# A change to a kernel

A Trainium2 kernel in Tile. Each change is traced through the code before it is run; then its result is given, and at the end why.

## The inputs

From the reference program:

~~~python
D_MODEL = 2048
BATCH = 1
SEQ = 256
DEPTH = 4
GRID_W = 64
CTX_LEN = 256
N_MIXERS = 3
D_BRANCH = D_MODEL
NORM_EPS = 1e-6
FOURIER_GROUPS = 8
HEAD_DIM = 64
N_HEADS = D_BRANCH // HEAD_DIM
N_KV_HEADS = 4
GQA_GROUP = N_HEADS // N_KV_HEADS
WINDOW = 128
BLOCK = 128
BAND = 3 * BLOCK
ROPE_BASE = 10000.0
ATTN_SCALE = HEAD_DIM ** -0.5
NEG_INF = -1e30
ATTN_IN = (N_HEADS + 2 * N_KV_HEADS) * HEAD_DIM + D_BRANCH
CONV_WIDTH = 31
N_FOURIER_LAYERS = (DEPTH + 2) // 3
N_ATTN_LAYERS = (DEPTH + 1) // 3
N_CONV_LAYERS = DEPTH // 3
kernel_name = 'hybrid_fourier_window_conformer_dit'
_drawn_inputs = setup_inputs
def setup_inputs(seed: int = 0) -> dict:
    key = jax.random.key(seed)
    ks = jax.random.split(key, 20)
    f32 = jnp.float32
    def nrm(k, shape, s):
        return jax.random.normal(k, shape, f32) * s
    d, e = D_MODEL, D_BRANCH
    return {
        'x': nrm(ks[0], (BATCH, SEQ, d), 1.0),
        'c': nrm(ks[1], (BATCH, d), 1.0),
        'ctx': nrm(ks[2], (BATCH, CTX_LEN, d), 1.0),
        'c_ctx': nrm(ks[3], (d,), 1.0),
        'norm_g': 1.0 + nrm(ks[4], (DEPTH, d), 0.05),
        'ada_w': nrm(ks[5], (DEPTH, d, 3 * d), 0.5 * d ** -0.5),
        'ada_b': nrm(ks[6], (DEPTH, 3 * d), 0.02),
        'four_w_in': nrm(ks[7], (N_FOURIER_LAYERS, d, 2 * e), d ** -0.5),
        'four_w_out': nrm(ks[8], (N_FOURIER_LAYERS, e, d), e ** -0.5),
        'attn_w_in': nrm(ks[9], (N_ATTN_LAYERS, d, ATTN_IN), d ** -0.5),
        'attn_sink': nrm(ks[10], (N_ATTN_LAYERS, N_HEADS), 0.5),
        'attn_w_out': nrm(ks[11], (N_ATTN_LAYERS, e, d), e ** -0.5),
        'conv_w_in': nrm(ks[12], (N_CONV_LAYERS, d, 3 * e), d ** -0.5),
        'conv_dw_w': nrm(ks[13], (N_CONV_LAYERS, CONV_WIDTH, e), CONV_WIDTH ** -0.5),
        'conv_dw_b': nrm(ks[14], (N_CONV_LAYERS, e), 0.02),
        'conv_ln_g': 1.0 + nrm(ks[15], (N_CONV_LAYERS, e), 0.05),
        'conv_ln_b': nrm(ks[16], (N_CONV_LAYERS, e), 0.02),
        'conv_w_out': nrm(ks[17], (N_CONV_LAYERS, e, d), e ** -0.5),
        'final_g': 1.0 + nrm(ks[18], (d,), 0.05),
    }
def setup_inputs(seed=0):
    import zlib
    import numpy as np
    out = dict(_drawn_inputs(seed))
    spreads = {}
    factors = {'ctx': 4.026,
     'norm_g': 3.09,
     'ada_b': 2.86,
     'attn_sink': 64.0,
     'conv_dw_b': 8.0,
     'conv_ln_g': 7.604,
     'conv_ln_b': 25.312}
    for name, (base, spread) in spreads.items():
        noise = np.random.default_rng([zlib.crc32(name.encode()), seed]).standard_normal(out[name].shape)
        drawn = base * np.exp(spread * noise) if base else spread * noise
        out[name] = __import__('jax').numpy.asarray(drawn.astype(out[name].dtype))
    for name, factor in factors.items():
        out[name] = (out[name] * factor).astype(out[name].dtype)
    return out
~~~

## The kernel

This version passes the check below. Parts that the changes do not touch are left out, as marked.

~~~python
import math
from contextlib import ExitStack
import numpy as np
import concourse.bass as bass
import concourse.tile as tile
from concourse import mybir
from concourse.masks import make_identity
from concourse._compat import with_exitstack
F32 = mybir.dt.float32
F32R = mybir.dt.float32r
BF16 = mybir.dt.bfloat16
AF = mybir.ActivationFunctionType
ALU = mybir.AluOpType
AX = mybir.AxisListType
PSUM = bass.MemoryType.PSUM
P = 128
D = 2048
KT = D // P
EPS = 1e-6
TAPS = 31
# ... lines 21 to 30 stand in the diff
SV = 26
SV1 = 28
SV2 = 22
LASTK = 1
WI = 5
OWN = 1
BS = 3
BS3 = 0
JZ = 8
A0Z = 2
PB1 = 0
# ... lines 42 to 49 stand in the diff
RP = 300
RP2 = 0
FH = 300
FJ = 3
FK = 0
NS1 = 2
TZ = 3
AWB = 4
RB = 4
# ... lines 59 to 64 stand in the diff
               conv_dw_b, conv_ln_g, conv_ln_b, conv_w_out, final_g, dft, rope, maskc, out):
    nc = tc.nc
    mm = nc.tensor.matmul
    cp = ctx.enter_context(tc.tile_pool(name="cp", bufs=1))
    wp = ctx.enter_context(tc.tile_pool(name="wp", bufs=1))
    ps_rs = ctx.enter_context(tc.tile_pool(name="ps_rs", bufs=1, space=PSUM))
    def rs_bank(n="rsb"):
        return ps_rs.tile([P, 512], F32, tag="rs", name=nm(n))
    def pool(st, name, space=None):
        kw = {} if space is None else {"space": space}
        return st.enter_context(tc.tile_pool(name=name, bufs=1, reuse_waits="tile", **kw))
    uid = [0]
    def nm(s):
        uid[0] += 1
        return f"{s}_{uid[0]}"
    def tmp(shape=(P, 512), dt=F32):
        return wp.tile(list(shape), dt, tag="tmp", bufs=TB, name=nm("tmp"))
    ident = cp.tile([P, P], F32, name="ident")
    make_identity(nc, ident)
    ones = cp.tile([P, P], F32, name="ones")
    nc.vector.memset(ones[:], 1.0)
    eps_t = cp.tile([P, 1], F32, name="eps_t")
    nc.vector.memset(eps_t[:], EPS)
    sel = cp.tile([P, 2], F32, name="sel")
    for o in range(2):
        nc.vector.tensor_reduce(sel[:, o:o + 1], ident[:, o:o + 97:32], axis=AX.X, op=ALU.add)
    sel8 = cp.tile([P, 8], F32, name="sel8")
    nc.vector.tensor_copy(sel8[:].rearrange("p (g o) -> p g o", g=4),
                          ident[:].rearrange("p (g r) -> p g r", g=4)[:, :, 0:2])
    one0 = cp.tile([P, 32], F32, name="one0")
    nc.gpsimd.memset(one0[:], 0.0)
    nc.gpsimd.memset(one0[:, 0:1], 1.0)
    csil = cp.tile([P, KT, 2], F32, name="csil")
    csil0 = cp.tile([P, 4, 32], F32, tag="csil0", name="csil0")
    nc.gpsimd.memset(csil0[:], 0.0)
    adabT = cp.tile([P, 192], F32, name="adabT")
    ngT = cp.tile([P, 64], F32, name="ngT")
    colT = cp.tile([P, 64], F32, name="colT")
    modc = [cp.tile([P, 48, 2 if l < 2 else 1], F32, name=f"modc{l}") for l in range(4)]
    def rows_T(dst, srcs, q=nc.scalar):
        n = sum(s.shape[0] for s in srcs)
        t = tmp((P, P))
        o = 0
        for s in srcs:
            q.dma_start(t[o:o + s.shape[0], :], s)
            o += s.shape[0]
        pt = rs_bank("rt")
        nc.tensor.transpose(pt[:, :n], t[:n, :], ident[:n, :n])
        if dst is not None:
            nc.vector.tensor_copy(dst, pt[:, :n])
        return pt
    def w_rows(w, k0, c0, n=2):
        return w[k0 * P:(k0 + n) * P, c0:c0 + 512].rearrange("(k p) c -> p k c", p=P)
    def w_pairs(w, g, c0):
        return w[g * 256:(g + 1) * 256, c0:c0 + 512].rearrange("(p e) c -> p e c", e=2)
    wbox = [None, None, 0, None, 0]
    every = [0, 0]
    def w_piece(src, deint=False, lo_eng=None, n=2, prio=SPLIT_PRIO):
        pl, nb = wbox[0], 2
        if wbox[3] is not None:
            wbox[4] += 1
            if wbox[4] % 3 == 1:
                pl, nb = wbox[3], 1
        raw = pl.tile([P, 2, 512], F32, tag="raw", bufs=nb, name=nm("raw"))
        if isinstance(src, list):
            for b, v in enumerate(src):
                nc.sync.dma_start(raw[:, :, b * 256:(b + 1) * 256], v)
        else:
            nc.sync.dma_start(raw[:, 0:n, :], src)
        pl, nb = wbox[0], 2
        if wbox[1] is not None:
            wbox[2] += 1
            if wbox[2] % 3 == 1:
                pl, nb = wbox[1], 1
        hi = pl.tile([P, 2, 512], F32R, tag="whi", bufs=nb, name=nm("whi"))
        lo = pl.tile([P, 2, 512], F32R, tag="wlo", bufs=nb, name=nm("wlo"))
        if deint:
            iv = raw[:, 0:n, :].rearrange("p k (g i e) -> p (k g) i e", g=2, e=2)
            hv = hi[:, 0:n, :].rearrange("p k (g e i) -> p (k g) i e", g=2, e=2)
            lv = lo[:, 0:n, :].rearrange("p k (g e i) -> p (k g) i e", g=2, e=2)
        else:
            iv, hv, lv = raw[:], hi[:], lo[:]
        eng = lo_eng or nc.vector
        if every[0] and lo_eng is None:
            every[1] += 1
            if every[1] % every[0] == 0:
                eng = nc.gpsimd
        with tc.high_priority(offset=prio):
            parts = n if eng is nc.vector else 1
            h = iv.shape[1] // parts
            for a in range(parts):
                c = slice(a * h, (a + 1) * h)
                nc.scalar.copy(hv[:, c], iv[:, c])
                eng.tensor_sub(lv[:, c], iv[:, c], hv[:, c].bitcast(F32))
        return hi, lo
    def gemm_T(outs, piece, rhs, kts, pump=None, span=(0, KT), n=2):
        for i, kt in enumerate(kts):
            whi, wlo = piece(kt)
            for ci, (o, first) in enumerate(outs):
                for k in range(n):
                    hh, hl = rhs(kt + k)
                    a, b = whi[:, k, ci * P:(ci + 1) * P], wlo[:, k, ci * P:(ci + 1) * P]
                    st = first and kt + k == span[0]
                    mm(o, a, hh, start=st, stop=False, skip_group_check=True)
                    mm(o, a, hl, start=False, stop=False, skip_group_check=True)
                    mm(o, b, hh, start=False, stop=kt + k == span[1] - 1, skip_group_check=True)
            if pump:
                pump()
    def outs4(banks):
        return [(b[:], True) for b in banks]
    def outs2(banks):
        return [(b[:, 256 * h:256 * h + 256], h == 0) for b in banks for h in range(2)]
    def gemm_N(accs, piece, lhs, kts, pump=None):
        for i, kt in enumerate(kts):
            whi, wlo = piece(kt)
            for m, acc in enumerate(accs):
                for k in range(2):
                    hh, hl = lhs(kt + k, m)
                    st = kt + k == 0
                    mm(acc[:], hh, whi[:, k, :], start=st, stop=False)
                    mm(acc[:], hh, wlo[:, k, :], start=False, stop=False)
                    mm(acc[:], hl, whi[:, k, :], start=False, stop=kt + k == KT - 1)
            if pump:
                pump()
    def ada_tiles(k, n, j, pl, pa):
        w = 2 * P * n
        for q in range(4):
            if j == 0 and q > 1:
                aw = wp.tile([P, D // 2], F32, tag="aw", bufs=AWB, name=nm("aw"))[:].rearrange("p (k c) -> p k c", k=4)
            else:
                aw = pl.tile([P, 4, 512], F32, tag="aw", bufs=2, name=nm("aw"))
            for i in range(2):
                c0 = (1 - i) * D + P * k
                nc.sync.dma_start(aw[:, :, i * P * n:(i + 1) * P * n],
                                  ada_w[0, q * 512:(q + 1) * 512, c0:c0 + P * n].rearrange("(k p) c -> p k c", p=P))
            for g in range(4):
                cs = csil[:, 4 * q + g, :] if q else csil0[:, g, :]
                mm(pa[32 * g:32 * g + cs.shape[-1], :w], cs, aw[:, g, :w],
# ... lines 203 to 205 left out
        with tc.high_priority(offset=FH if j < FJ else 0):
            a = tmp()
            nc.scalar.copy(a[:, :w], pa[:, :w])
            for i in range(2 * n):
                mm(pa[:, 2 * i:2 * i + 2], a[:, i * P:(i + 1) * P], sel[:], start=True, stop=True)
            for i, c0 in enumerate((16 + k, k)):
                dst = modc[0][:, c0:c0 + n, :]
                nc.vector.tensor_add(dst, pa[:, 2 * n * i:2 * n * (i + 1)].rearrange("p (k o) -> p k o", o=2),
                                     adabT[:, c0:c0 + n].unsqueeze(2).to_broadcast([P, n, 2]))
                if i == 0:
                    nc.vector.scalar_tensor_tensor(dst, dst, 1.0, ngT[:, k:k + n].unsqueeze(2).to_broadcast([P, n, 2]),
                                                   op0=ALU.add, op1=ALU.mult)
        yield
    def ada_group(l, s, st):
        pa = acc = None
        for kt in range(KT):
            aw = st.get(l, s, kt)
            if st.pe:
                fp = pa is None
# ... lines 225 to 232 stand in the diff
            else:
                cc = csil[:, kt, 0:1]
                fd = acc is None
                if fd:
                    acc = cp.tile([P, D], F32, tag="adacc", name=nm("adacc"))
                w = D // 2
                for i in range(2):
                    cs = slice(w * i, w * i + w)
                    if fd:
                        ins = nc.vector.tensor_scalar(acc[:, cs], aw[i][:], cc, None, op0=ALU.mult)
                    else:
                        ins = nc.vector.scalar_tensor_tensor(acc[:, cs], aw[i][:], cc, acc[:, cs],
                                                             op0=ALU.mult, op1=ALU.add)
                    if ada_v.behind is not None:
                        tc.add_manual_dep(ins.ins, ada_v.behind.ins.name,
                                          mybir.DependencyInfo(mybir.DependencyClass.NoSync, mybir.DependencyReason.DATA),
                                          reason="the start of a layer goes first")
                        ada_v.behind = None
            yield
        no = 2 if acc is None else 1
        if acc is not None:
            fp = pa is None
            if fp:
                pa = rs_bank("pa")
            for g in range(4):
                mm(pa[32 * g:32 * g + 32, :], one0[:], acc[:, 512 * g:512 * g + 512],
                   start=fp, stop=True, skip_group_check=True)
        a = tmp()
        nc.scalar.copy(a[:], pa[:])
        for j in range(4):
            mm(pa[:, 8 * j:8 * j + 8], a[:, j * P:(j + 1) * P], sel8[:], start=True, stop=True, skip_group_check=True)
        no = min(no, 2 if l < 2 else 1)
        dst = modc[l][:, 16 * s:16 * s + 16, 0:no]
        c0 = 48 * l + 16 * s
        for o in range(no):
            dv = modc[l][:, 16 * s:16 * s + 16, o].rearrange("p (g j) -> p g j", g=4)
            nc.vector.tensor_add(dv, pa[:, :32].rearrange("p (j g o) -> p g j o", g=4, o=2)[:, :, :, o],
                                 adabT[:, c0:c0 + 16].rearrange("p (g j) -> p g j", g=4))
        if s == 1:
            g = ngT[:, 16 * l:16 * l + 16].unsqueeze(2).to_broadcast([P, 16, no])
            nc.vector.scalar_tensor_tensor(dst, dst, 1.0, g, op0=ALU.add, op1=ALU.mult)
        yield
    psa_box = [None]
    class Stream:
# ... lines 277 to 280 left out
        def get(self, l, s, kt):
            aw = []
            for h in range(2):
                t = wp.tile([P, D // 2], F32, tag="aw", bufs=AWB, name=nm("aw"))
                c0 = s * D + h * (D // 2)
                nc.sync.dma_start(t[:], ada_w[l, kt * P:(kt + 1) * P, c0:c0 + D // 2])
# ... lines 287 to 291 left out
        def pump(self, k):
# ... lines 293 to 303 left out
        def plan(self, quarters, steps):
            self.rate = max(0.0, (4 * quarters - self.done) / steps)
            self.goal = 4 * quarters
        def step(self):
            if self.done < self.goal:
                self.pump(self.rate)
            elif self.open:
                self.close()
        def until(self, l, s):
            need = KT * (self.todo.index((l, s)) + 1)
            self.credit = 0.0
            self.pump(max(0, need - self.done))
            if self.done == need:
                self.close()
    ada_a = Stream(True, [(0, 2), (1, 0), (1, 1)])
    ada_v = Stream(False, [(1, 2)] + [(l, s) for l in (2, 3) for s in range(3)])
    def shift(l, kt, o):
        return modc[l][:, kt, o:o + 1]
    def scale(l, kt, o):
# ... lines 323 to 329 stand in the diff
        dg = tmp()
        nc.vector.tensor_scalar(dg[:, :P], ident[:], r[:, 0:1], None, op0=ALU.mult)
# ... lines 332 to 337 stand in the diff
        nc.scalar.copy(rs[:], pt[:, :256])
        return rs
    class Stats:
        def __init__(self, tag="ss", eng=None, late=False):
# ... lines 342 to 349 stand in the diff
            elif self.k:
                self.eng.tensor_add(self.ss[:], self.ss[:], dst[:, :256])
            self.k += 1
            if self.late:
                return
            if self.k == KT - LASTK:
                self.pt = rs_bank("pss")
                self.col(self.ss)
            elif self.k > KT - LASTK:
                self.col(dst)
        def flush(self):
            self.pt = rs_bank("pss")
            for i, t in enumerate([self.ss] + self.last):
                self.col(t, i == 0, i == len(self.last))
        def col(self, t, first=None, stop=None):
            first = self.k == KT - LASTK if first is None else first
            stop = self.k == KT if stop is None else stop
            for m in range(2):
                mm(self.pt[:, m:m + 1], t[:, m * P:(m + 1) * P], ones[:, 0:1],
# ... lines 369 to 376 stand in the diff
    built = [None]
    def build_h(xt, rs, l, kt, o, hh, hl):
        t = tmp()
        n = xt.shape[-1]
        nc.vector.scalar_tensor_tensor(t[:, :n], xt, scale(l, kt, o), rs, op0=ALU.mult, op1=ALU.mult)
        nc.scalar.activation(hh, t[:, :n], AF.Identity, bias=shift(l, kt, o), scale=1.0)
        built[0] = nc.vector.scalar_tensor_tensor(hl, t[:, :n], shift(l, kt, o), hh.bitcast(F32),
# ... lines 384 to 391 stand in the diff
            self.l, self.rs, self.done = l, None, 0
            t = cp.tile([P, 128], F32, tag="csil0", name=nm("sh"))
            self.sh, self.col = t[:, 0:2 * KT].rearrange("p (k r) -> p k r", r=2), t[:, 64:68]
            sv = modc[l][:, 0:16, 0]
# ... lines 396 to 402 stand in the diff
            nc.scalar.copy(hx[kt][:, :, 256:WX], self.sh[:, kt, :].unsqueeze(2).to_broadcast([P, 2, WX - 256]))
        def rhs(self, kt):
            return hx[kt][:, 0, :], hx[kt][:, 1, :]
        def norm(self, st):
            with tc.high_priority(offset=CH):
                st.flush()
                r = wp.tile([P, 4], F32, tag="rcol", bufs=2, name=nm("rcol"))
                nc.scalar.activation(r[:, :2], st.cols()[:, 0:2], AF.Sqrt, bias=eps_t[:], scale=1.0 / D)
                nc.vector.reciprocal(r[:, :2], r[:, :2])
                dg = tmp()
                nc.scalar.mul(dg[:, :P], ident[:], r[:, 0:1])
                nc.scalar.mul(dg[:, P:2 * P], ident[:], r[:, 1:2])
            yield
            with tc.high_priority(offset=CH):
                self.prs = rs_bank("prs")
                mm(self.prs[:, :256], ones[:], dg[:, :256], start=True, stop=True)
                self.rs = cp.tile([P, 256], F32, tag="ss", name=nm("rstd"))
                nc.scalar.copy(self.rs[:], self.prs[:, :256])
            yield
        def build(self, n):
            for kt in range(self.done, min(KT, self.done + n)):
                build_h(xT[kt][:], self.rs[:], self.l, kt, 0, hx[kt][:, 0, 0:256], hx[kt][:, 1, 0:256])
            self.done = min(KT, self.done + n)
        def leave(self, dst, bank, func, i):
            col = self.col[:, i:i + 1]
            nc.scalar.copy(col, bank[:, 256:257])
            t = tmp()
            nc.vector.tensor_mul(t[:, :256], bank[:, 0:256], self.rs[:])
            nc.scalar.activation(dst, t[:, :256], func, bias=col, scale=1.0)
    def boundary(st, l, hold=False):
        def build(kt, rs):
            build_h(xT[kt][:], rs, l, kt, 0, *new_hx(kt))
        def first(prs):
            build(0, prs)
            build(1, prs)
        with tc.high_priority(offset=CH):
            rs = st.rstd(first)
            for kt in range(2, HPK):
                build(kt, rs[:])
        ada_v.behind = built[0]
        if hold:
            yield
        for kt in range(HPK, KT):
            build(kt, rs[:])
    def split(hh, hl, src):
        nc.scalar.copy(hh, src)
        nc.vector.tensor_sub(hl, src, hh.bitcast(F32))
    xT = [cp.tile([P, 256], F32, name=f"xT{k}") for k in range(KT)]
    def load_dft(pl):
        raw = tmp()
        raw2 = tmp()
# ... lines 454 to 459 left out
    def fourier_u(accs, tabs, wk, psd, ys, w, dtag):
# ... lines 461 to 464 left out
        for t, b in zip(u2, accs[2:]):
            nc.scalar.copy(t[:], b[:])
        for s in range(w // 256):
            if s:
                us = split_r(u2)
            bs = [psd.tile([P, 512], F32, tag=dtag, bufs=2, name=nm("pb")) for _ in range(2)]
            for g in range(2):
                yield
                for p in range(2):
                    cs = slice(g * 256 + p * P, g * 256 + p * P + P)
                    o = bs[p][:, 256 * g:256 * g + 256]
                    for m, (uh, ul) in enumerate(us):
                        mm(o, uh[:, cs], tm[0][m], start=m == 0, stop=False)
                        mm(o, uh[:, cs], tm[1][m], start=False, stop=False)
                        mm(o, ul[:, cs], tm[0][m], start=False, stop=m == 1)
            t2 = tmp()
            nc.scalar.copy(t2[:], bs[1][:])
# ... lines 482 to 533 left out
    hxp = ctx.enter_context(tc.tile_pool(name="hxp", bufs=1, reuse_waits="tile"))
# ... lines 535 to 545 left out
    psD = pool(l0, "psD0", PSUM)
    psa_box[0] = pool(l0, "psada0", PSUM)
# ... lines 548 to 554 left out
        return ada_tiles(*steps[j], j, aw0, psa_box[0].tile([P, 512], F32, tag="ada", name=nm("pa")))
# ... lines 556 to 564 left out
    def to_channels(s, w):
        for i, t in enumerate(nat[s]):
# ... lines 567 to 573 left out
            if m:
                for kk in range(w // 256):
                    pt = psA.tile([P, 512], F32, tag="acc", bufs=4, name=nm("pxt"))
# ... lines 577 to 601 left out
    wi = four_w_in[0]
# ... lines 603 to 605 left out
    h0 = [(hxp.tile([P, 512], F32R, tag=f"hx{k}", name=nm("hh")),
           hp.tile([P, 512], F32R, tag=f"hl{k}", name=nm("hl"))) for k in range(KT)]
# ... lines 608 to 613 left out
        for kt in range(steps[j][0], sum(steps[j])):
# ... lines 615 to 618 left out
    for o in range(2):
        if o:
            rs[1] = to_channels(1, 512)
        cs = slice(256 * o, 256 * o + 256)
        with tc.high_priority(offset=CH):
            h_start(0, (o,))
        for cg in range(4):
            if cg % 2:
                next(nxt)
            banks = [psA.tile([P, 512], F32, tag="acc", bufs=4, name=nm("accz")) for _ in range(2)]
            for ci, (oo, first) in enumerate(outs2(banks)):
                hh, hl = (t[:, cs] for t in h0[0])
# ... lines 631 to 648 left out
        for cg in range(4):
# ... lines 650 to 653 left out
            accs = [psA.tile([P, 512], F32, tag="acc", bufs=4, name=nm("accz")) for _ in range(4)]
# ... lines 655 to 672 left out
    wk = pool(l0, "wk0")
    tabs = load_dft(wk)
    rbox[0] = wk
    yh = [None] * KT
    def split_y0(kt):
        yh[kt] = (hxp.tile([P, 512], F32R, tag=f"hx{kt}", name=nm("yh")),
# ... lines 679 to 688 left out
    for cg in range(4):
        accs = [psA.tile([P, 512], F32, tag="acc", bufs=4, name=nm("accu")) for _ in range(4)]
# ... lines 691 to 708 left out
    st, stc = Stats(), Stats("ssc")
    def res0(accs, cg, o):
        for ci in range(4):
            kt = 4 * cg + ci
            dst, sc = (cTk(kt), stc) if o else (xT[kt][:], st)
# ... lines 714 to 716 left out
    for cg in range(4):
        accs = [psA.tile([P, 512], F32, tag="acc", bufs=4, name=nm("acco")) for _ in range(4)]
        def piece(kt):
# ... lines 720 to 723 left out
        if cg == 3:
            sqrt_table(st.ss[:, 0:1])
            tail = {kt: piece(kt) for kt in range(KT - 4, KT, 2)}
            for o in range(2):
                cs = slice(256 * o, 256 * o + 256)
# ... lines 729 to 738 left out
    for _ in bnd:
# ... lines 740 to 743 left out
    wk = pool(l1, "wk1")
# ... lines 745 to 773 left out
    wi = attn_w_in[0]
    at = ExitStack()
# ... lines 776 to 778 left out
    pump1 = ada_v.step
# ... lines 780 to 782 left out
        return psA.tile([P, 512], F32, tag="acc", bufs=3, name=nm(n))
# ... lines 784 to 791 left out
    def do_q(g):
        accs = [accA("accq") for _ in range(2)]
# ... lines 794 to 803 left out
        for i in range(4):
            pt = psT("pqt")
# ... lines 806 to 814 left out
    def do_kv():
        for kt in range(KT):
            build_h(cTk(kt), rsc[:], 1, kt, 1, hc[kt // 2][:, 0, kt % 2, :], hc[kt // 2][:, 1, kt % 2, :])
        pt = psT("sinkp")
        mm(pt[:, :32], ones[0:1, :], sk1[:], start=True, stop=True)
        nc.vector.tensor_scalar(nsink[:], pt[:, :32], -1.0, None, op0=ALU.mult)
        accs = [accA("acckv"), psSS("acckv"), psSS("acckv"), psS.tile([P, 512], F32, tag="o", name="acckv")]
        gemm_N(accs, lambda kt: w_piece(w_rows(wi, kt, D)), lhs1, range(0, KT, 2))
        for m in range(4):
# ... lines 824 to 835 left out
            for hl, dst in ((0, kTh), (1, kTl)):
                pt = psT("pkt")
# ... lines 838 to 843 left out
    on = [None] * 16
    npt = [0]
    def do_attn(g, qT):
# ... lines 847 to 850 left out
        for i in range(4):
            pTs = []
            for h in (2 * i, 2 * i + 1):
# ... lines 854 to 856 left out
                for m in range(2):
# ... lines 858 to 868 left out
                    pt = psT("ppt")
                    for k in range(4):
                        nc.tensor.transpose(pt[:, k * P:(k + 1) * P], pe[:, k * P:(k + 1) * P], ident[:])
                    (nc.vector.tensor_copy if m else nc.scalar.copy)(
                        pT[:, :, m, :], pt[:].rearrange("p (k q) -> p k q", k=4))
            po = psS.tile([P, 512], F32, tag="o", name=nm("po"))
            for k in range(4):
                for h in range(2):
                    mm(po[64 * h:64 * h + 64, :256], vt[k][:, g * 64:(g + 1) * 64],
# ... lines 878 to 880 left out
            for m in range(2):
# ... lines 882 to 888 left out
                nc.tensor.transpose(po[:, 256 + m * P:256 + (m + 1) * P], eb[:].rearrange("p h d -> p (h d)"),
                                    ident[:])
            rb = wk.tile([P, 256], F32, tag="rb", bufs=2, name=nm("rb"))
            nc.scalar.copy(rb[:], po[:, 256:])
            j = 4 * g + i
            if j % 2 == 0:
                on[j // 2] = pc_.tile([P, 2, 256], F32, tag=f"cT{j // 2}", name=nm("on"))
# ... lines 896 to 902 left out
    yh = [None] * 8
    def rhsx(kt):
        return hx[kt][:, 0, 0:256], hx[kt][:, 1, 0:256]
    for g in range(4):
        accs = [accA("accz") for _ in range(2)]
        gemm_T(outs2(accs), lambda kt: w_piece(w_rows(wi, kt, 2560 + g * 512)), rhsx, range(0, KT, 2), pump1)
        for i in range(2):
            sz = tmp()
# ... lines 911 to 915 left out
            yh[2 * g + i] = t
# ... lines 917 to 919 left out
    psa_box[0] = pool(xs, "psada2", PSUM)
    def acc2(s, n=2):
        return [psA.tile([P, 512], F32, tag="acc", bufs=4, name=nm(s)) for _ in range(n)]
    def out_proj(l, piece, rhs, pmp, after, nxt=None):
        st = Stats(late=nxt is not None)
        dfr = None
        for cg in range(4):
            pm = pmp
            if cg == 3 and nxt:
                dfr = nxt()
                todo = iter(range(12))
                def pm():
                    pmp()
                    for kt in [k for k in (next(todo, None), next(todo, None)) if k is not None]:
                        dfr.start(kt)
                outs = outs2(acc2("acco"))
            elif cg == 3:
                sqrt_table(st.ss[:, 0:1])
                bk = acc2("acco", 3)
                outs = [(bk[0][:, :256], True), (bk[0][:, 256:], False), (bk[1][:, :256], True), (bk[2][:, :256], True)]
            else:
                outs = outs2(acc2("acco"))
            gemm_T(outs, lambda kt: piece(kt, cg), rhs, range(0, KT, 2), pm)
            for ci in range(4):
                kt = 4 * cg + ci
                nc.vector.scalar_tensor_tensor(xT[kt][:], outs[ci][0], gate(l, kt, 0), xT[kt][:],
                                               op0=ALU.mult, op1=ALU.add)
                if cg == 3 and nxt:
                    dfr.start(kt)
                st.add(xT[kt][:])
# ... lines 950 to 976 stand in the diff
    l2 = ExitStack()
    hp = pool(l2, "h2")
    wk = pool(l2, "wk2")
    psD = pool(l2, "psD2", PSUM)
    wi = conv_w_in[0]
    NP = 256 + 2 * PAD
    gp = [wk.tile([P, NP], F32, tag=f"gp{i}", name=f"gp{i}") for i in range(4)]
    for t in gp:
        nc.gpsimd.memset(t[:], 0.0)
# ... lines 986 to 1030 stand in the diff
            nc.gpsimd.tensor_mul(gt[:, PAD:PAD + 256], sa[:, 256 * ci:256 * ci + 256], sg[:, 256 * ci:256 * ci + 256])
            pv = psD.tile([P, 512], F32, tag="cv", bufs=2, name=nm("pv"))
            if T0A:
                nc.scalar.activation(pv[:, :256], gt[:, 0:256], AF.Identity, bias=colT[:, kt:kt + 1],
                                     scale=dwT[:, kt, 0:1])
            else:
                nc.vector.tensor_scalar(pv[:, :256], gt[:, 0:256], dwT[:, kt, 0:1], colT[:, kt:kt + 1],
                                    op0=ALU.mult, op1=ALU.add)
            for t in range(1, TAPS):
                nc.vector.scalar_tensor_tensor(pv[:, :256], gt[:, t:t + 256], dwT[:, kt, t:t + 1], pv[:, :256],
                                               op0=ALU.mult, op1=ALU.add)
            nc.scalar.copy(cv[kt][:], pv[:, :256])
            if kt == 0:
                nc.vector.tensor_copy(csum[:], pv[:, :256])
            elif CSP > kt:
                nc.gpsimd.tensor_add(csum[:], cv[kt][:], csum[:])
            else:
                nc.vector.tensor_add(csum[:], pv[:, :256], csum[:])
    def ln_part():
        for _ in range(LNW):
# ... lines 1051 to 1077 stand in the diff
        between.step()
        pump2()
# ... lines 1080 to 1086 stand in the diff
            nc.scalar.activation(zt[:], accs[i][:], AF.Silu)
            zall += [zt[:, :256], zt[:, 256:]]
        if cg == LNP:
            between.put(ln_part())
    between.finish()
    ada_v.plan(T2O, SV2)
    def nxt3():
        ada_v.until(3, 1)
        ada_v.plan(T3S, 8)
        return Deferred(3)
    st, dfr = out_proj(2, lambda kt, cg: w_piece(w_rows(conv_w_out[0], kt, cg * 512)),
                       lambda kt: (yh[kt][:, 0, :], yh[kt][:, 1, :]), pump2, None, nxt3)
    l2.close()
    l3 = ExitStack()
    hp = pool(l3, "h3")
    wk = pool(l3, "wk3")
    psD = pool(l3, "psD3", PSUM)
    tabs = load_dft(wk)
    wi = four_w_in[1]
    ys = [hp.tile([P, 2, 256], F32, tag=f"y{g}", name=f"y3_{g}") for g in range(8)]
    yh = [hp.tile([P, 2, 256], F32R, tag=f"yh{k}", name=f"yh3_{k}") for k in range(KT)]
    ada_v.plan(28, 60)
    rbox[0] = wk
    def pump5():
# ... lines 1111 to 1114 left out
        ada_v.step()
    def pump5u():
        ada_v.step()
        dfr.build(2)
    def split_y3(cg):
        between.finish()
        for kt in range(4 * cg, 4 * cg + 4):
            split(yh[kt][:, 0, :], yh[kt][:, 1, :], ys[kt // 2][:, kt % 2, :])
    for cg in range(4):
        def piece_z(kt):
            return w_piece(w_rows(wi, kt, D + cg * 512), deint=True)
        if cg:
            accs = acc2("accz")
            gemm_T(outs2(accs), piece_z, rhsx, range(0, KT, 2), pump5)
# ... lines 1129 to 1131 left out
        else:
            banks = acc2("accz") + [psD.tile([P, 512], F32, tag="cv", bufs=2, name=nm("accz")) for _ in range(2)]
            first_chunk(dfr, st, banks, piece_z, pump5)
            for i, b in enumerate(banks):
                dfr.leave(ys[i // 2][:, i % 2, :], b, AF.Silu, i)
        accs = acc2("accu")
        gemm_N(accs, lambda kt: w_piece(w_rows(wi, kt, cg * 512)),
               lambda kt, m: (hx[kt][:, 0, m * P:(m + 1) * P], hx[kt][:, 1, m * P:(m + 1) * P]),
               range(0, KT, 2), pump5u if cg == 0 else ada_v.step)
        between.put(fourier_u(accs, tabs, wk, psD, ys[2 * cg:2 * cg + 2], 256, "cv"))
    ada_v.until(3, 2)
# ... lines 1143 to 1148 left out
    onat = [[wk.tile([P, 512], F32, name=f"on{m}_{q}") for q in range(4)] for m in range(2)]
    xg = {}
    def fin(kt):
        t = wk.tile([P, 256], F32, tag="xg", bufs=5, name=nm("xg"))
        nc.scalar.mul(t[:], xT[kt][:], colT[:, 48 + kt:49 + kt])
        xg[kt] = t
        if kt % 4 == 3:
            for m in range(2):
                pt = psD.tile([P, 512], F32, tag="cv", bufs=2, name=nm("pfin"))
                for k in range(4):
                    nc.tensor.transpose(pt[:, k * P:(k + 1) * P], xg[kt - 3 + k][:, m * P:(m + 1) * P], ident[:])
                nc.vector.tensor_copy(onat[m][kt // 4][:], pt[:])
    st = out_proj(3, lambda kt, cg: w_piece(w_pairs(four_w_out[1], kt // 2, cg * 512)),
                  lambda kt: (yh[kt][:, 0, :], yh[kt][:, 1, :]), pump6, fin)
    rf = wk.tile([P, 2], F32, name="rf")
    nc.scalar.activation(rf[:], st.cols()[:, 0:2], AF.Sqrt, bias=eps_t[:], scale=1.0 / D)
# ... lines 1165 to 1172 left out
def _dft():
# ... lines 1174 to 1176 left out
    cs = [(np.cos(w * n * (2 * s + e)), np.sin(w * n * (2 * s + e))) for e in range(2)]
# ... lines 1178 to 1221 left out
~~~

## The check

Each version is built for the chip and then run in the instruction-level simulator with its race detector on. The run must end, and the outputs must be finite and agree with the reference within bounds. A version can fail by a data race, a semaphore race, a deadlock, NaN or inf, wrong values, a read of memory that it has not written, or a refusal by the build. The simulator fills memory that was never written with NaN and refuses most reads of bytes that still belong to an earlier tile. Tile gives a tile its slot at its first write; tiles of one tag take their slots in the order in which the code first writes them, while other ready work may be reordered; a deadlock over slots is found when the kernel is built.

## Change 1, to the kernel above

~~~diff
--- before.py
+++ after.py
@@ -21,10 +21,12 @@
 PAD = TAPS // 2
 SPLIT_PRIO = 300
 A0U = 7.5
-T0U = 8.5
-T0O = 12
-T1 = 18
-T1O = 22
+T0U = 6.5
+T0O = 9
+T1 = 14.25
+T1O = 18.25
+T2 = 21
+T2Z = 21
 T2O = 24
 T3S = 24.5
 SA = 22
@@ -42,8 +44,6 @@
 PB1O = 0
 PB2 = 0
 CSP = 15
-LSP = 0
-MSP = 0
 T0A = 1
 LNW = 4
 EV3 = 2
@@ -59,6 +59,7 @@
 TB = 3
 CH = 300
 HPK = 6
+NORM = 3, 4
 @with_exitstack
 def dit_kernel(ctx: ExitStack, tc: tile.TileContext, x, c, ctxt, c_ctx, norm_g, ada_w, ada_b,
                four_w_in, four_w_out, attn_w_in, attn_sink, attn_w_out, conv_w_in, conv_dw_w,
@@ -225,8 +226,12 @@
                 if fp:
                     pa = psa_box[0].tile([P, 512], F32, tag="ada", name=nm("pa"))
                 cs = csil[:, kt, :]
-                if fp:
+                if fp and kt < 4:
                     cs = csil0[:, kt, :]
+                elif fp:
+                    cs = cp.tile([P, 128], F32, tag="csil0", name="cpad")[:, :32]
+                    nc.vector.memset(cs, 0.0)
+                    nc.vector.tensor_copy(cs[:, 0:2], csil[:, kt, :])
                 for g in range(4):
                     mm(pa[32 * g:32 * g + cs.shape[-1], :], cs, aw[g // 2][:, 512 * (g % 2):512 * (g % 2) + 512],
                        start=fp, stop=kt == KT - 1, skip_group_check=True)
@@ -323,7 +328,7 @@
         return modc[l][:, 16 + kt, o:o + 1]
     def gate(l, kt, o):
         return modc[l][:, 32 + kt, o:o + 1]
-    def rstd_bc(sc, tag="ss", first=None):
+    def rstd_bc(sc, tag="ss", first=None, keep=False):
         r = wp.tile([P, 4], F32, tag="rcol", bufs=2, name=nm("rcol"))
         nc.scalar.activation(r[:, :2], sc, AF.Sqrt, bias=eps_t[:], scale=1.0 / D)
         nc.vector.reciprocal(r[:, :2], r[:, :2])
@@ -332,6 +337,8 @@
         nc.scalar.mul(dg[:, P:2 * P], ident[:], r[:, 1:2])
         pt = rs_bank("prs")
         mm(pt[:, :256], ones[:], dg[:, :256], start=True, stop=True)
+        if keep:
+            return pt[:, :256]
         if first:
             first(pt[:, :256])
         rs = cp.tile([P, 256], F32, tag=tag, name=nm("rstd"))
@@ -342,8 +349,10 @@
             self.k, self.tag, self.eng, self.late = 0, tag, eng or nc.vector, late
             self.ss = cp.tile([P, 256], F32, tag=tag, name=nm("ss"))
             self.last = []
-        def add(self, src):
-            dst = self.ss if self.k == 0 else tmp()
+        def add(self, src, out=None):
+            if self.k == 0 or self.k >= KT - LASTK:
+                out = None
+            dst = self.ss if self.k == 0 else tmp() if out is None else out
             nc.scalar.square(dst[:, :256], src)
             if self.k >= KT - LASTK:
                 self.last.append(dst)
@@ -369,8 +378,8 @@
                    start=first and m == 0, stop=stop, skip_group_check=True)
         def cols(self):
             return self.pt
-        def rstd(self, first=None):
-            return rstd_bc(self.cols()[:, 0:2], self.tag, first)
+        def rstd(self, first=None, keep=False):
+            return rstd_bc(self.cols()[:, 0:2], self.tag, first, keep)
     def sqrt_table(s):
         t = wp.tile([P, 4], F32, tag="rcol", bufs=2, name=nm("warm"))
         nc.scalar.activation(t[:, 0:1], s, AF.Sqrt)
@@ -384,8 +393,8 @@
                                                   op0=ALU.add, op1=ALU.subtract)
     hx = [None] * KT
     WX = 258
-    def new_hx(kt):
-        hx[kt] = hxp.tile([P, 2, WX], F32R, tag=f"hx{kt}", name=nm("hx"))
+    def new_hx(kt, w=256):
+        hx[kt] = hxp.tile([P, 2, w], F32R, tag=f"hx{kt}", name=nm("hx"))
         return hx[kt][:, 0, 0:256], hx[kt][:, 1, 0:256]
     class Deferred:
         def __init__(self, l):
@@ -396,7 +405,7 @@
             nc.scalar.copy(self.sh[:, :, 0].bitcast(F32R), sv)
             nc.vector.tensor_sub(self.sh[:, :, 1], sv, self.sh[:, :, 0])
         def start(self, kt):
-            hh, hl = new_hx(kt)
+            hh, hl = new_hx(kt, WX)
             nc.scalar.activation(hh, xT[kt][:], AF.Identity, scale=scale(self.l, kt, 0))
             nc.vector.scalar_tensor_tensor(hl, xT[kt][:], scale(self.l, kt, 0), hh.bitcast(F32),
                                            op0=ALU.mult, op1=ALU.subtract)
@@ -950,27 +959,27 @@
                 if after:
                     after(kt)
         return (st, dfr) if nxt else st
-    def first_chunk(dfr, st, banks, piece, pump, third=None):
+    def first_chunk(dfr, st, banks, piece, pump):
         norm = dfr.norm(st)
         step = [0]
         def pm():
             pump()
             i = step[0]
             step[0] += 1
-            if i in (1, 2):
+            if i in NORM:
                 next(norm)
-            elif i == 3 and third:
-                third()
-            elif i > 3:
+            elif i > NORM[1]:
                 dfr.build(2)
         gemm_T([(b[:, 0:WX], True) for b in banks], piece, dfr.rhs, range(0, KT, 2), pm)
     ada_v.until(1, 2)
+    ada_v.plan(T1O, SV1)
+    if not PB1O:
+        every[0] = 0
+    st = out_proj(1, lambda kt, cg: w_piece(w_rows(attn_w_out[0], kt, cg * 512)),
+                  lambda kt: (yh[kt // 2][:, 0, kt % 2, :], yh[kt // 2][:, 1, kt % 2, :]), pump1, None)
     ada_v.until(2, 1)
-    ada_v.plan(T1O, SV1)
+    list(boundary(st, 2))
     every[0] = 0
-    st, dfr = out_proj(1, lambda kt, cg: w_piece(w_rows(attn_w_out[0], kt, cg * 512)),
-                       lambda kt: (yh[kt // 2][:, 0, kt % 2, :], yh[kt // 2][:, 1, kt % 2, :]), pump1, None,
-                       lambda: Deferred(2))
     l1.close()
     cst.close()
     wbox[1] = wbox[3] = pool(xs, "wB")
@@ -986,45 +995,34 @@
     cv = [wk.tile([P, 256], F32, tag=f"cv{k}", name=f"cv{k}") for k in range(KT)]
     csum = wk.tile([P, 256], F32, name="csum")
     dwT = wk.tile([P, KT, 32], F32, name="dwT")
-    dwr = [wk.tile([P, 512], F32, tag="zt", bufs=8, name=nm("dwr")) for _ in range(4)]
-    for i, t in enumerate(dwr):
-        nc.scalar.dma_start(t[:TAPS, :], conv_dw_w[0, :, i * 512:(i + 1) * 512])
     def load_dw():
-        pt = psa_box[0].tile([P, 512], F32, tag="ada", name="pdw")
         for i in range(4):
+            t = tmp((TAPS, 512))
+            nc.scalar.dma_start(t[:TAPS, :], conv_dw_w[0, :, i * 512:(i + 1) * 512])
+            pt = psD.tile([P, 512], F32, tag="cv", bufs=2, name=nm("pdw"))
             for k in range(4):
-                c0 = P * i + 32 * k
-                nc.tensor.transpose(pt[:, c0:c0 + TAPS], dwr[i][:TAPS, k * P:(k + 1) * P], ident[:TAPS, :TAPS])
-        nc.vector.tensor_copy(dwT[:, :, :TAPS], pt[:].rearrange("p (k t) -> p k t", t=32)[:, :, :TAPS])
+                nc.tensor.transpose(pt[:, k * 32:k * 32 + TAPS], t[:TAPS, k * P:(k + 1) * P], ident[:TAPS, :TAPS])
+            nc.vector.tensor_copy(dwT[:, 4 * i:4 * i + 4, :TAPS],
+                                  pt[:, :128].rearrange("p (k t) -> p k t", t=32)[:, :, :TAPS])
     cnt = [0]
     def lo_eng():
         cnt[0] += 1
         return nc.vector if cnt[0] <= PB2 else nc.gpsimd
+    ada_v.pe = True
+    ada_v.plan(T2, 64)
     pump2 = ada_v.step
-    ada_v.plan(T1O, 64)
     def piece_ga(kt, cg):
         return w_piece([wi[kt * P:(kt + 2) * P, c0:c0 + 256].rearrange("(k p) c -> p k c", p=P)
                         for c0 in (cg * 256, D + cg * 256)], lo_eng=lo_eng())
-    def pump2b():
-        pump2()
-        dfr.build(2)
     for cg in range(8):
-        if cg:
-            accs = acc2("accg")
-        else:
-            banks = acc2("accg") + [psD.tile([P, 512], F32, tag="cv", bufs=2, name=nm("accg")) for _ in range(2)]
+        accs = acc2("accg")
         sa = wk.tile([P, 512], F32, tag="sa", bufs=2, name=nm("sa"))
         sg = wk.tile([P, 512], F32, tag="sg", bufs=2, name=nm("sg"))
-        if cg:
-            gemm_T(outs2(accs), lambda kt: piece_ga(kt, cg), rhsx, range(0, KT, 2), pump2b if cg == 1 else pump2)
-            nc.scalar.copy(sa[:], accs[0][:])
-            nc.scalar.activation(sg[:], accs[1][:], AF.Sigmoid)
-        else:
-            first_chunk(dfr, st, banks, lambda kt: piece_ga(kt, 0), pump2, load_dw)
-            for i in range(2):
-                dfr.leave(sa[:, 256 * i:256 * i + 256], banks[i], AF.Identity, i)
-            for i in range(2):
-                dfr.leave(sg[:, 256 * i:256 * i + 256], banks[2 + i], AF.Sigmoid, 2 + i)
+        gemm_T(outs2(accs), lambda kt: piece_ga(kt, cg), rhsx, range(0, KT, 2), pump2)
+        if cg == 0:
+            load_dw()
+        nc.scalar.copy(sa[:], accs[0][:])
+        nc.scalar.activation(sg[:], accs[1][:], AF.Sigmoid)
         for ci in range(2):
             kt = 2 * cg + ci
             gt = gp[kt % 4]
@@ -1051,27 +1049,29 @@
             yield
         pmean = psD.tile([P, 512], F32, tag="cv", bufs=2, name="pmean")
         mm(pmean[:, :256], ones[:], csum[:], start=True, stop=True)
-        mean = wk.tile([P, 256], F32, name="mean")
-        nc.scalar.mul(mean[:], pmean[:, :256], 1.0 / D)
-        st2 = Stats(eng=nc.gpsimd if LSP else None)
+        nc.scalar.mul(pmean[:, :256], pmean[:, :256], 1.0 / D)
+        psq = psD.tile([P, 512], F32, tag="cv", bufs=2, name="psq")
+        st2 = Stats()
         yield
         for kt in range(KT):
-            (nc.gpsimd if kt < MSP else nc.vector).tensor_sub(cv[kt][:], cv[kt][:], mean[:])
-            st2.add(cv[kt][:])
+            nc.vector.tensor_sub(cv[kt][:], cv[kt][:], pmean[:, :256])
+            st2.add(cv[kt][:], psq[:, 256 * (kt % 2):256 * (kt % 2) + 256])
             if kt % 3 == 2:
                 yield
-        rs2 = st2.rstd()
+        rs2 = st2.rstd(keep=True)
         yield
         for kt in range(KT):
             while kt >= len(zall):
                 yield
-            nc.vector.tensor_mul(cv[kt][:], cv[kt][:], rs2[:])
+            nc.vector.tensor_mul(cv[kt][:], cv[kt][:], rs2)
             nc.scalar.activation(cv[kt][:], cv[kt][:], AF.Silu, bias=colT[:, 32 + kt:33 + kt],
                                  scale=colT[:, 16 + kt:17 + kt])
             nc.vector.tensor_mul(cv[kt][:], cv[kt][:], zall[kt])
             split(yh[kt][:, 0, :], yh[kt][:, 1, :], cv[kt][:])
             if kt % 2:
                 yield
+    ada_v.pe = False
+    ada_v.plan(T2Z, 32)
     yh = [hp.tile([P, 2, 256], F32R, tag=f"yh{k}", name=f"yh2_{k}") for k in range(KT)]
     zall = []
     def pump2z():
@@ -1080,7 +1080,7 @@
     LNP = 0
     for cg in range(4):
         accs = acc2("accz")
-        gemm_T(outs2(accs), lambda kt: w_piece(w_rows(wi, kt, 2 * D + cg * 512), lo_eng=lo_eng()), rhsx,
+        gemm_T(outs2(accs), lambda kt: w_piece(w_rows(wi, kt, 2 * D + cg * 512), lo_eng=nc.gpsimd if cg < 2 else None), rhsx,
                range(0, KT, 2), pump2z)
         for i in range(2):
             zt = wk.tile([P, 512], F32, tag="zt", bufs=8, name=nm("zt"))
~~~

### Trace

**Step 1, the hunks.**
- Constants: new `T0U`, `T0O`, `T1 = 14.25`, `T1O = 18.25`, `T2 = T2Z = 21`, `NORM = 3, 4`; `LSP` and `MSP` go.
- `ada_group`: a first PE pass at `kt >= 4` builds its stationary operand in a new `cp` tile of tag `"csil0"`.
- `rstd_bc`, `Stats.add`, `Stats.rstd`: `keep` returns the PSUM bank; `out` gives the squares a destination.
- `new_hx`: width 256 by default, `WX` in `Deferred.start`.
- `first_chunk`: `third` goes; norm steps at pumps 3 and 4.
- Layer 1 exit: `out_proj(1, ...)` without `Deferred`, then `until(2, 1)` and `boundary(st, 2)`.
- Conv: `load_dw` uses `tmp` and the `"cv"` banks; `ada_v.pe = True` for eight groups, then `False`.
- `ln_part`: `pmean`, `psq` and `rs2` stay in PSUM.
- z gemm: `lo_eng` becomes GpSimd for `cg < 2`, else None.

**Step 2, `Stats.add` with `out`.** At kt 0, `out` is None and `dst` is `ss`. At kt 1, `dst` is `psq[:, 256:512]`: a ScalarE fp32 write to PSUM, then `tensor_add(ss, ss, dst)` with one SBUF and one PSUM input, which VectorE may take according to the Trainium skill's PSUM page (at most one tensor input from PSUM). At kt 7 the half is again 256:512. At kt 15, `self.k >= KT - LASTK` forces a `tmp`, which matters because `col(dst)` makes it a matmul operand and TensorE reads SBUF only. This closes on that condition.

**Step 3, `pmean` and the cv banks.** `nc.scalar.mul(pmean[:, :256], pmean[:, :256], 1.0 / D)` is fp32 in place. `pmean` and `psq` take the two `"cv"` slots. No other printed `"cv"` tile is written before layer 3, since the z loop uses `acc2`. `tensor_sub(cv, cv, pmean)` has one PSUM input. Legal.

**Step 4, `rs2` held in the single `"rs"` bank.** Could an `ada_v` group end in this window and ask for `rs_bank("pa")`? After the conv phase the goal is `T2` = 21, that is 84 units, and `T2Z` = 21 gives the same 84. So `plan(T2Z, 32)` has rate 0 and no group runs on during the z gemm, leaving the bank to `rs2`. It closes on `T2Z = 21`, provided 84 is reached before.

**Step 5, `new_hx` width.** `boundary` builds 256 columns; `rhsx` reads `[:, 0, 0:256]`. Only `Deferred` needs columns 256 and 257 and it asks for `WX`. Closed.

**Step 6, `first_chunk`.** Pumps run at i = 0..7; `next(norm)` at 3 and 4, then builds at 5, 6, 7: six tiles. `pump5u` builds two more per step through the next gemm, whose pieces come in kt order. At its trip j, tiles 2j and 2j+1 are needed, and the six already made lead. The pump of trip j comes after its matmuls, and by then 6 + 2j tiles are built, up to all 16, never fewer than the 2j + 2 needed. Closed.

**Step 7, `load_dw`.** `t = tmp((TAPS, 512))` is written by DMA in rows 0..30 and read as `t[:TAPS, ...]`; the transposes fill 31 columns in each 32, and only `[:, :, :TAPS]` is copied. All bytes read are written. Closed.

**Step 8, where `ada_v` stands when `pe` turns on.** `ada_v.todo` is (1,2), (2,0), (2,1), (2,2), (3,0), (3,1), (3,2), with 16 units each. `plan(T1O, SV1)` sets goal 4 × 18.25 = 73 over 28 steps, and `out_proj(1, ...)` pumps 4 × 8 = 32 times, so 73 is reached (the body of `pump` is left out; `done` against `KT` units is fixed by `until`). `until(2, 1)` needs 48 and pumps nothing. Since 73 = 64 + 9, group (3,0) has done kt 0..8 on VectorE, with `acc` set and `pa` None.

**Step 9, the conv phase.** `ada_v.pe = True; ada_v.plan(T2, 64)` sets goal 84, and 8 × 8 = 64 pumps follow, at rate 11/64. The first unit is (3,0) kt 9: `fp` is true and `kt < 4` false, so

`cs = cp.tile([P, 128], F32, tag="csil0", name="cpad")[:, :32]`

followed by a memset and a copy. All 32 columns are written, so the four matmuls fill all 128 partitions of `pa`. The values are right. The tag is that of `csil0`, and `cp` has `bufs=1`: one slot. Units 74..80 are kt 10..15 and end the group.

**Step 10, is `csil0` read after `cpad`?** Unit 81 is (3,1) kt 0, still under `pe = True`, because the goal is 84. `pa` is None in the new generator, so `fp` is true and `kt < 4` holds:

`cs = csil0[:, kt, :]`

The original tile is read after `cpad` has, in code order, been written into the same slot. A tile's release depends on all its accessors, so `csil0` keeps the slot until these four matmuls are done, and the `cpad` memset waits for that release.

**Step 11, can those matmuls go ahead of `cpad`?** They write a new `pa`, `psa_box[0].tile([P, 512], F32, tag="ada", ...)`, in the pool `psada2`, made by `pool()` with `bufs=1`. The earlier tile of that tag is the `pa` of (3,0), first written by the kt 9 matmuls, which read `cpad`. Tiles of one tag are first written in code order, so the (3,1) `pa` needs the (3,0) `pa` written and released. The chain is: `cpad` memset → release of `csil0` → (3,1) kt 0 matmul → slot of `pa` (3,0) → (3,0) kt 9 matmul → `cpad`. It closes on itself. Reordering of other ready work does not open it, as every link is a slot or data dependency.

**Step 12, does the count need to be exact?** If the start were off by a unit or two, (3,0) would still be between kt 4 and 15 and the goal would still pass 80. The cycle needs only those two facts. In the old code `ada_v.pe` stayed False and the tag's next users, the `Deferred` tiles, came after the last printed `csil0` read; the order is new here.

**Step 13, weighing.** The PSUM moves in `ln_part`, the new widths and the taps load close. The `csil0` slot cycle arises on every schedule and would be met when the kernel is built, before any value is computed. The forecast is a deadlock over slots.

Verdict before the run: it deadlocks (chance of passing: 5 in 100).

### Result

The version deadlocked.

~~~text
DeadlockException: Deadlock detected!
Tile cpad_11474 (needed by I-11475, InstMemset from kernel.py::233) is waiting for a slot of tag 'csil0' of pool 'cp' (bufs=1); all of that tag's slots are held by csil0_82.
Tile aw_2103_12045 (needed by I-12046, InstDMACopy from kernel.py::291) is waiting for a slot of tag 'aw' of pool 'wp' (bufs=4); all of that tag's slots are held by aw_2042_11469, aw_2043_11471, aw_2077_11775, aw_2078_11777.
Tile whi_2427_15292 (needed by I-15294, InstTensorCopy from kernel.py::158) is waiting for a slot of tag 'whi' of pool 'wB' (bufs=1); all of that tag's slots are held by whi_2415_15189.
Tile raw_2442_15430 (needed by I-15431, InstDMACopy from kernel.py::134) is waiting for a slot of tag 'raw' of pool 'wB' (bufs=1); all of that tag's slots are held by raw_2431_15328.
Tile whi_2432_15330 (needed by I-15332, InstTensorCopy from kernel.py::158) is waiting for a slot of tag 'whi' of pool 'wA' (bufs=2); all of that tag's slots are held by whi_2418_15221, whi_2424_15260.
Tile raw_2439_15398 (needed by I-15399, InstDMACopy from kernel.py::134) is waiting for a slot of tag 'raw' of pool 'wA' (bufs=2); all of that tag's slots are held by raw_2426_15290, raw_2434_15360.
If the tiles on a line above must be live at the same time, raise bufs= for their tag or give some of them another tag.
  line 1217, in kernel: with tile.TileContext(nc) as tc:
~~~

## Trying a fix

Steps 9 to 11 found it: cpad_11474 waits for the one slot of tag csil0, held by csil0_82 for (3,1) kt 0. Groups with `l >= 2` must stop reading `csil0`; choosing by layer lets each build its own `cpad`, in the same slot and without new space.

~~~diff
--- before.py
+++ after.py
@@ -227,8 +227,8 @@
                     pa = psa_box[0].tile([P, 512], F32, tag="ada", name=nm("pa"))
                 cs = csil[:, kt, :]
-                if fp and kt < 4:
+                if fp and l < 2:
                     cs = csil0[:, kt, :]
                 elif fp:
-                    cs = cp.tile([P, 128], F32, tag="csil0", name="cpad")[:, :32]
+                    cs = cp.tile([P, 128], F32, tag="csil0", name=nm("cpad"))[:, :32]
                     nc.vector.memset(cs, 0.0)
                     nc.vector.tensor_copy(cs[:, 0:2], csil[:, kt, :])
~~~

All `ada_a` groups have `l < 2` and start at kt 0, so their `csil0` reads precede the first `cpad`. Group (3,1) then fills a second `cpad` once the kt 9 matmuls of (3,0) release the first; no link returns. Space is unchanged and all 32 columns are written. The remaining risk is a fault hidden behind the deadlock: (3,1) starts on TensorE and ends on VectorE, and PSUM tiles are held in `ln_part`. Chance of passing: 85 in 100.

The patched version passed the check.

The run confirms that the deadlock is gone and none follows; the two changed lines of the patch did not run apart, and the patched version was not run on a chip. It cures the fault for the check and gives up no part of the change or overlap: the `"ada"` bank already ordered the two groups. "Groups with `l >= 2` must stop reading `csil0`" is too strong: a tag of its own for `cpad` would also open the cycle, if the extra space fits.

## Why change 1 failed

A one-slot tag cannot take a second tile while the first has a later reader that waits on the second. The rule comes from the code and from Tile's slot order. Before the change every first PE pass read `csil0`, no printed line turned `pe` on for `ada_v`, and the tag's next users, the `Deferred` tiles, came after the last printed read.

On a chip. The build stops while the instructions are being ordered, so no program exists and nothing reaches a chip.

The trace in hindsight. Steps 10 and 11 decided it: the late read of `csil0`, and the closed chain through the `"ada"` bank.

Step 9 is false in "Units 74..80 are kt 10..15": unit 74 is kt 9, so 74..80 are kt 9..15, seven units. The conclusion is unaffected.

Step 8 rested on the left-out body of `pump`. The message settles that `csil0` still held the slot when `cpad` needed it. It names neither the reader nor the `"ada"` link of step 11. The patched version moves that one read off `csil0` and passes, which bears out step 10. The closings of steps 2 to 7 had no result until that run, which passed with those hunks in place.

To carry over. When a change writes a new tile under a one-slot tag, look for any later read of the tile that already holds the slot, in later groups of the same generator too, and check whether that read waits on the new tile.
